# A change to a kernel

A Trainium2 kernel in raw Bass. Each change is traced through the code before it is run; then its result is given, and at the end why.

## The inputs

From the reference program:

~~~python
D_MODEL = 2048
BATCH = 1
SEQ = 256
DEPTH = 2
MIX_WIDTH = D_MODEL
MLSTM_WIDTH = MIX_WIDTH // 2
MLSTM_HEADS = 4
MLSTM_DV = MLSTM_WIDTH // MLSTM_HEADS
MLSTM_DK = MLSTM_DV // 2
MLSTM_CHUNK = 64
POOL_WIDTH = MIX_WIDTH - MLSTM_WIDTH
POOL_WINDOWS = (2, 4, 8, 16)
POOL_GROUP = POOL_WIDTH // len(POOL_WINDOWS)
EVEN_SIZES = (MLSTM_HEADS * MLSTM_DK, MLSTM_HEADS * MLSTM_DK, MLSTM_WIDTH, MLSTM_WIDTH, MLSTM_HEADS, MLSTM_HEADS, POOL_WIDTH)
EVEN_IN = sum(EVEN_SIZES)
GLA_HEADS = 4
GLA_DK_TOTAL = D_MODEL // 2
GLA_DV_TOTAL = D_MODEL
GLA_DK = GLA_DK_TOTAL // GLA_HEADS
GLA_DV = GLA_DV_TOTAL // GLA_HEADS
GLA_GATE_RANK = 16
GLA_TAU = 16.0
GLA_CHUNK = 32
ODD_SIZES = (GLA_DK_TOTAL, GLA_DK_TOTAL, GLA_DV_TOTAL, GLA_DV_TOTAL, GLA_GATE_RANK)
ODD_IN = sum(ODD_SIZES)
PEER_KEYS = 128
PEER_EXPERTS = PEER_KEYS * PEER_KEYS
PEER_HEADS = 8
PEER_QDIM = 256
PEER_HALF = PEER_QDIM // 2
PEER_TOPK = 16
PEER_BLOCK = 128
N_EVEN = (DEPTH + 1) // 2
N_ODD = DEPTH // 2
def setup_inputs(seed: int = 0) -> dict:
    key = jax.random.key(seed)
    ks = jax.random.split(key, 21)
    f32 = jnp.float32
    def nrm(k, shape, std):
        return jax.random.normal(k, shape, f32) * std
    def gain(k, shape):
        return 1.0 + 0.02 * jax.random.normal(k, shape, f32)
    return {
        'x': jax.random.normal(ks[0], (BATCH, SEQ, D_MODEL), f32),
        'e_norm': gain(ks[1], (N_EVEN, D_MODEL)),
        'e_w_in': nrm(ks[2], (N_EVEN, D_MODEL, EVEN_IN), D_MODEL ** -0.5),
        'e_b_igate': nrm(ks[3], (N_EVEN, MLSTM_HEADS), 0.1),
        'e_b_fgate': 3.0 + nrm(ks[4], (N_EVEN, MLSTM_HEADS), 0.5),
        'e_head_gain': gain(ks[5], (N_EVEN, MLSTM_WIDTH)),
        'e_w_pool': nrm(ks[6], (N_EVEN, len(POOL_WINDOWS), POOL_GROUP, POOL_GROUP), POOL_GROUP ** -0.5),
        'e_pool_scale': gain(ks[7], (N_EVEN, POOL_WIDTH)),
        'e_w_out': nrm(ks[8], (N_EVEN, MIX_WIDTH, D_MODEL), MIX_WIDTH ** -0.5),
        'o_norm': gain(ks[9], (N_ODD, D_MODEL)),
        'o_w_in': nrm(ks[10], (N_ODD, D_MODEL, ODD_IN), D_MODEL ** -0.5),
        'o_w_gate': nrm(ks[11], (N_ODD, GLA_GATE_RANK, GLA_DK_TOTAL), GLA_GATE_RANK ** -0.5),
        'o_b_gate': nrm(ks[12], (N_ODD, GLA_DK_TOTAL), 0.1),
        'o_head_gain': gain(ks[13], (N_ODD, GLA_DV_TOTAL)),
        'o_w_out': nrm(ks[14], (N_ODD, GLA_DV_TOTAL, D_MODEL), GLA_DV_TOTAL ** -0.5),
        'f_norm': gain(ks[15], (DEPTH, D_MODEL)),
        'f_w_q': nrm(ks[16], (DEPTH, D_MODEL, PEER_HEADS * PEER_QDIM), D_MODEL ** -0.5),
        'f_sub_keys': nrm(ks[17], (DEPTH, PEER_HEADS, 2, PEER_KEYS, PEER_HALF), PEER_HALF ** -0.5),
        'f_u': nrm(ks[18], (DEPTH, PEER_EXPERTS, D_MODEL), D_MODEL ** -0.5),
        'f_v': nrm(ks[19], (DEPTH, PEER_EXPERTS, D_MODEL), PEER_HEADS ** -0.5),
        'final_norm': gain(ks[20], (D_MODEL,)),
    }
def setup_inputs(seed=0):
    import zlib
    import numpy as np
    out = dict(_drawn_inputs(seed))
    spreads = {}
    factors = {'e_b_igate': 200.0, 'o_head_gain': 28.488, 'final_norm': 23.652}
    for name, (base, spread) in spreads.items():
        noise = np.random.default_rng([zlib.crc32(name.encode()), seed]).standard_normal(out[name].shape)
        drawn = base * np.exp(spread * noise) if base else spread * noise
        out[name] = jnp.asarray(drawn.astype(out[name].dtype))
    for name, factor in factors.items():
        out[name] = (out[name] * factor).astype(out[name].dtype)
    return out
~~~

## The kernel

This version passes the check below. Parts that the changes do not touch are left out, as marked.

~~~python
from contextlib import ExitStack
import concourse.bass as bass
import numpy as np
from concourse import mybir
F32 = mybir.dt.float32
F32R = mybir.dt.float32r
BF16 = mybir.dt.bfloat16
U32 = mybir.dt.uint32
ALU = mybir.AluOpType
ACT = mybir.ActivationFunctionType
AX = mybir.AxisListType
P = 128
D = 2048
T = 256
TB = T // P
KB = D // P
# ... lines 17 to 25 left out
N_KEYS = 128
HEADS = 8
TOPK = 16
ITEMS = TB * HEADS
PARTS = 2
HALF = N_KEYS // PARTS
SC_TOKENS = 32
SC_TURNS = T // SC_TOKENS
WPARTS = 3
PIECES = 8
PIECE = KB * T // PIECES
SC_FIRST = HALF // 4 + 1
COEFFS = 2 * HALF + (N_KEYS - HALF)
SLAB = 1024
RING = 4
# ... lines 41 to 55 left out
XT, HT = 0, 4096
# ... lines 57 to 65 left out
def decoder_kernel(nc, xT, dense0, dense1, u0, u1, v_tab, keys, gains, gates_in, w_pool, inv_count,
                   w_glow, w_gate, out):
    ctx = ExitStack()
    with ctx:
        def sb(name, shape, dt=F32):
            return ctx.enter_context(nc.sbuf_tensor(name, shape, dt))
        def S(name):
# ... lines 73 to 80 stand in the diff
        w_hi = sb("w_hi", [P, RING, SLAB], F32R)
        gain = sb("gain", [P, 128])
        gbias = sb("gbias", [P, 2])
        ones = sb("ones", [P, P])
        iota = sb("iota", [P, P])
        ident = sb("ident", [P, P])
# ... lines 87 to 93 stand in the diff
        rstd = sb("rstd", [P, T])
        e12_base = nc.sbuf_base
        e12 = sb("e12", [P, 2, ITEMS, TOPK])
# ... lines 97 to 102 stand in the diff
        ps = ctx.enter_context(nc.psum_tensor("ps", [P, 8, 512], F32))
        s_x = [S(f"s_x{c}") for c in range(4)]
        s_landed = [S(f"s_landed{s}") for s in range(RING)]
        s_gain = S("s_gain")
        s_consts = S("s_consts")
        s_spill = S("s_spill")
        s_reload = S("s_reload")
# ... lines 110 to 112 left out
        s_lo = S("s_lo")
        s_used = S("s_used")
        s_evac = S("s_evac")
# ... lines 116 to 160 left out
        s_att = S("s_att")
        s_o_ps = S("s_o_ps")
        s_o = S("s_o")
        s_osq = S("s_osq")
        s_silu = S("s_silu")
        s_sc_ps = S("s_sc_ps")
        s_sc = S("s_sc")
# ... lines 168 to 173 stand in the diff
        s_hot1 = S("s_hot1")
        s_hot2 = S("s_hot2")
        s_hot_free = S("s_hot_free")
        s_g = S("s_g")
        s_chi = S("s_chi")
        s_clo = S("s_clo")
        def at(o, n, k=None):
            a = big[:, o:o + n]
            return a if k is None else a.rearrange("p (k t) -> p k t", k=k)
        def pool_bank(j):
            return ps[:, (5, 6, 7, 2)[j // 2], T * (j % 2):T * (j % 2) + T]
# ... lines 185 to 187 left out
        def o_sum(h):
            return ps[:, 5 + h % 2, 0:T]
# ... lines 190 to 198 left out
        def sc_turns(layer, part):
            return (layer * PARTS + part) * SC_TURNS
        def bank(b, n=512, k=None):
            a = ps[:, b, 0:n]
            return a if k is None else a.rearrange("p (k t) -> p k t", k=k)
        def banks(b, nb):
            return ps[:, b:b + nb, :].rearrange("p b n -> p (b n)")
# ... lines 206 to 210 left out
        SQ_TILES = {0: 4, 1: KB, 2: 4, 3: KB, 4: 4}
        SQ0 = {k: sum(SQ_TILES[j] for j in range(k)) for k in range(5)}
        CHUNKS = KB // 2
# ... lines 214 to 216 left out
        def _(sp):
# ... lines 218 to 220 left out
            def load(slot, n, src, wait=True):
                if wait:
                    sp.wait_ge(s_used, n - (RING - 1))
                sp.dma_start(w_raw[:, slot, :], src).then_inc(s_landed[slot], 16)
            for layer, (dense, u) in enumerate(((dense0, u0), (dense1, u1))):
# ... lines 226 to 233 left out
                with sp.Fori(0, 2 * N_KEYS // RING) as i:
# ... lines 235 to 243 left out
                with sp.Fori(HALF // 4, N_KEYS // 4) as i:
# ... lines 245 to 252 left out
        def _(pool):
# ... lines 254 to 262 left out
            pool.dma_start(wg[:, :, 0:4], gates_in[:, 0:KB, 0:4]).then_inc(s_consts, 16)
            pool.dma_start(wg[:, :, 32:36], gates_in[:, 0:KB, 4:8]).then_inc(s_consts, 16)
            pool.dma_start(gbias[0:4, :], gates_in[0:4, KB, 0:2]).then_inc(s_consts, 16)
# ... lines 266 to 274 left out
            step(pool.memset(tri01[:, :], 1.0))
            step(pool.affine_select(out=tri01[:, 0:P], in_=tri01[:, 0:P], compare_op=ALU.is_ge, fill=0.0,
# ... lines 277 to 298 left out
            pool.wait_ge(s_evac, BLOCK0["o", 0])
            step(pool.tensor_tensor(tiles(E_S2, 0), tiles(E_PT, 0), tiles(E_PT, 0, 1), ALU.add))
            step(pool.tensor_tensor(tiles(E_S4, 2), tiles(E_S2, 2), tiles(E_S2, 2, 2), ALU.add))
            step(pool.tensor_tensor(tiles(E_S2, 4), tiles(E_S4, 4), tiles(E_S4, 4, 4), ALU.add))
            step(pool.tensor_tensor(tiles(E_S4, 6), tiles(E_S2, 6), tiles(E_S2, 6, 8), ALU.add))
# ... lines 304 to 328 left out
            def add_squares(k, tiles):
                for j in range(1, tiles):
                    pool.wait_ge(s_sq, SQ0[k] + (j if SQ_TILES[k] == KB else j // 4) + 1)
                    first = at(HT, T) if j == 1 else rstd[:, :]
# ... lines 333 to 336 left out
            for layer in range(2):
# ... lines 338 to 340 left out
                pool.wait_ge(s_evac, BLOCK0["wq", layer])
                for c in range(PIECES):
                    pool.wait_ge(s_used, SLAB0["wq", layer] + 3 * c + 1)
# ... lines 344 to 356 left out
                for c in range(PIECES):
                    pool.wait_ge(s_used, SLAB0["vt", layer] + HALF + KB + 4 * c)
                    pool.dma_start(at(XT + PIECE * c, PIECE), spill[:, PIECE * c:PIECE * (c + 1)]).then_inc(s_reload, 16)
                add_squares(2 * layer + 2, KB // 2)
                if layer == 0:
                    pool.wait_ge(s_used, SLAB0["qk", 1])
# ... lines 363 to 366 left out
        def _(act):
# ... lines 368 to 373 left out
            def hi(slot, n):
                act.wait_ge(s_landed[slot], (n // RING + 1) * 16 if isinstance(n, int) else (n - slot) * 4 + 16)
                act.activation(w_hi[:, slot, :], w_raw[:, slot, :], ACT.Copy).then_inc(s_hi, 1)
# ... lines 377 to 410 left out
            def block_to(name, layer, o, func=ACT.Copy, width=T, skip=0, scale=1.0, hi_part=None):
                n0 = SLAB0[name, layer]
                turnwise = [0]
                def evac(b):
                    if isinstance(b, int):
                        par = b % 2
                        dst = at(o + skip + b * width, T)
                    else:
                        par = 1 - turnwise[0] % 2
                        turnwise[0] += 1
                        dst = big[:, bass.ds(b * width + (o + skip), T)]
                    act.wait_ge(s_used, b * 2 + (n0 + 2))
                    act.activation(dst, bank(par, T), func, scale=scale).then_inc(s_evac, 1)
                return evac
            def v_groups(layer, ngroups, o, row):
                n0 = SLAB0["v", layer]
                for g in range(ngroups):
# ... lines 428 to 435 left out
                    def evac(g=g):
                        act.wait_ge(s_used, n0 + 8 * g + 8)
                        for tb in range(TB):
                            act.activation(at(o + row * tb + 512 * g, 512), bank(3 + 2 * (g % 2) + tb),
                                           ACT.Copy).then_inc(s_vevac, 1)
# ... lines 441 to 443 left out
            def norm(k, fill, n0=None):
                act.wait_ge(s_sum, k + 1)
                act.activation(stdv[:, :], bank(2, T), ACT.Sqrt, bias=epst[:, 0:1], scale=1.0 / D).then_inc(s_std, 1)
# ... lines 447 to 451 left out
            def out_squares(layer):
                n0, b0 = SLAB0["out", layer], BLOCK0["out", layer]
                def sq(b):
                    act.wait_ge(s_evac, b + (b0 + 1))
                    if isinstance(b, int):
                        src, dst = at(XT + b * T, T), at(HT + b * T, T)
                    else:
                        src, dst = big[:, bass.ds(b * T + XT, T)], big[:, bass.ds(b * T + HT, T)]
                    act.activation(dst, src, ACT.Square).then_inc(s_sq, 1)
# ... lines 461 to 477 left out
            def chunk_hi(c):
                act.activation(act_hi_t[:, 2 * c:2 * c + 2, :], at(HT + 512 * c, 512, 2), ACT.Copy).then_inc(s_ahi, 1)
# ... lines 480 to 483 left out
            def even():
# ... lines 485 to 514 left out
                def pooled(tiles):
                    for j in tiles:
                        act.wait_ge(s_pool_ps, j // 2 * 2 + 2)
                        act.activation(at(HT + T * j, T), pool_bank(j), ACT.Copy,
# ... lines 519 to 534 left out
                act.wait_ge(s_used, SLAB0["out", 0] - 1)
# ... lines 536 to 543 left out
            def odd():
                n0 = SLAB0["qk", 1]
                for c in range(4):
                    if c == 2:
                        hi(0, n0)
                        hi(1, n0 + 1)
# ... lines 550 to 555 left out
                act.activation(big[0:G_RANK, O_GLT:O_GLT + T], ps[0:G_RANK, 7, 0:T], ACT.Copy).then_inc(s_gl, 1)
# ... lines 557 to 578 left out
                for b in range(KB):
# ... lines 580 to 590 left out
                def v_evac(g):
                    act.wait_ge(s_used, SLAB0["v", 1] + 8 * g + 8)
                    for tb in range(TB):
                        act.activation(at(O_V + 2048 * tb + 512 * g, 512), bank(V_BANKS[g % 2][tb]),
                                       ACT.Copy).then_inc(s_vevac, 1)
                def o_evac(h):
                    act.wait_ge(s_o_ps, h + 1)
                    act.activation(at(O_KE + 1024 * h, 1024), banks(O_BANK, 2), ACT.Square).then_inc(s_osq, 1)
                    act.activation(at(HT + 1024 * h, 1024), banks(O_BANK, 2), ACT.Copy).then_inc(s_o, 1)
                act.wait_ge(s_evac, BLOCK0["out", 1])
                for g in range(G_HEADS):
                    for q in range(8):
                        if g and q == 0:
                            v_evac(g - 1)
                        if g == G_HEADS - 1 and q == 6:
                            act.wait_ge(s_used, SLAB0["out", 1] - 2)
# ... lines 607 to 619 left out
                        hi(n % RING, n)
# ... lines 621 to 625 left out
            def experts(layer):
# ... lines 627 to 630 left out
                def q_evac(b):
                    if isinstance(b, int):
                        par = b % 2
                    else:
                        par = 1 - q_turn[0] % 2
                        q_turn[0] += 1
                    act.wait_ge(s_used, b * 2 + (qbase + 2))
                    if not (isinstance(b, int) and b < 2 and layer == 0):
                        act.wait_ge(s_sc_ps, b + 16 * layer)
                    act.activation(at(K_QS + T * par, T), bank(par, T), ACT.Copy).then_inc(s_evac, 1)
                s_turn = [0]
                def sc_save(q):
                    if isinstance(q, int):
                        if q < 0:
                            return
                        par, head = q % 2, q // 2
                        act.wait_ge(s_sc_ps, 16 * layer + q + 2)
                        act.activation(sc[:, :, head, par, :], bank(2 + par, T, TB), ACT.Copy).then_inc(s_sc, 1)
                    else:
                        par = s_turn[0] % 2
                        s_turn[0] += 1
                        act.wait_ge(s_sc_ps, q + (16 * layer + 2))
                        src = big[:, bass.ds(q * P + K_SC, 2048 + P)]
                        dst = src.rearrange("p (a n) -> p a n", n=P)[:, 0:17:16, :]
                        act.activation(dst, bank(2 + par, T, TB), ACT.Copy).then_inc(s_sc, 1)
# ... lines 656 to 676 stand in the diff
                act.activation(cv[:, :, :], cv[:, :, :], ACT.Exp).then_inc(s_cexp, 1)
                with act.Fori(ITEMS, N_KEYS // 4) as i:
# ... lines 679 to 684 stand in the diff
                def c_hi(block_, buf):
                    src = at(block_ * T, T) if isinstance(block_, int) else big[:, bass.ds(block_ * T, T)]
# ... lines 687 to 692 stand in the diff
                for s in range(4, 8):
                    hi(s % 4, vbase + s)
                    c_hi(s, s)
                for h in range(2):
                    with act.Fori(1 - h, HALF // 8) as i:
                        for s in range(8):
                            hi(s % 4, i * 8 + (vbase + HALF * h + s))
                            c_hi(i * 8 + s, s)
                act.wait_ge(s_g, SC_TURNS * 8 * (layer + 1) + 4)
                with act.Fori(HALF // 4, N_KEYS // 4) as i:
                    for s in range(8):
                        hi(s % 4, i * 8 + (vbase + s))
# ... lines 705 to 715 left out
        def _(dve):
# ... lines 717 to 721 left out
            def lo(slot, n):
                dve.wait_ge(s_hi, n + 1)
                dve.tensor_tensor(w_lo[:, slot, :], w_raw[:, slot, :], w_hi[:, slot, :].bitcast(F32),
                                  ALU.subtract).then_inc(s_lo, 1)
            def ahead(n0):
                for s in range(RING):
                    lo(s, n0 + s)
            def stream(name, layer, nslabs):
                n0 = SLAB0[name, layer]
                with dve.Fori(1, nslabs // RING) as i:
                    for s in range(RING):
                        lo(s, i * RING + (n0 + s))
            def v_groups(layer, ngroups):
                n0 = SLAB0["v", layer]
                for g in range(ngroups):
                    for s in range(8):
                        if g or s >= 4:
                            lo(s % 4, n0 + 8 * g + s)
            def residual(layer):
                n0 = SLAB0["out", layer]
                def add(b, par):
                    dve.wait_ge(s_used, b * 2 + (n0 + 2))
                    dst = at(XT + b * T, T) if isinstance(b, int) else big[:, bass.ds(b * T + XT, T)]
                    dve.tensor_tensor(dst, dst, bank(par, T), ALU.add).then_inc(s_evac, 1)
                add(0, 0)
                with dve.Fori(1, KB // 2) as i:
                    lo(0, i * 4 + n0)
                    lo(1, i * 4 + (n0 + 1))
                    add(i * 2 - 1, 1)
                    lo(2, i * 4 + (n0 + 2))
                    lo(3, i * 4 + (n0 + 3))
                    add(i * 2, 0)
                lo(0, n0 + 32)
                lo(1, n0 + 33)
                add(KB - 1, 1)
            def next_two(name, layer, b):
                n = SLAB0[name, layer] + 2 * b + 4
                lo(n % RING, n)
                lo((n + 1) % RING, n + 1)
            def chunk_lo(fill, c):
                dve.wait_ge(s_ahi, CHUNKS * fill + c + 1)
                dve.tensor_tensor(act_lo_t[:, 2 * c:2 * c + 2, :], at(HT + 512 * c, 512, 2),
                                  act_hi_t[:, 2 * c:2 * c + 2, :].bitcast(F32), ALU.subtract).then_inc(s_alo, 1)
            def norm(k, fill, n0=None):
# ... lines 766 to 778 left out
                if n0 is not None:
                    lo(2, n0 + 2)
                    lo(3, n0 + 3)
            def even():
                dve.wait_ge(s_gain, 16)
                lo(0, 0)
                lo(1, 1)
# ... lines 786 to 792 left out
                chain(dve.tensor_scalar(rows(0), ps[0:4, 7, 0:T], gbias[0:4, 0:1], None, ALU.add))
                chain(dve.tensor_scalar(rows(3), ps[32:36, 7, 0:T], gbias[0:4, 1:2], None, ALU.add))
# ... lines 795 to 800 left out
                chain(dve.tensor_tensor_scan(rows(3), rows(1), rows(2), 0.0, ALU.add, ALU.add))
# ... lines 802 to 804 left out
                dve.tensor_tensor(rows(1), rows(0), rows(3), ALU.add).then_inc(s_rows, 1)
                v_groups(0, 2)
                ahead(SLAB0["p", 0])
                def masked(h):
                    dve.wait_ge(s_d_ps, h + 1)
                    dve.tensor_tensor(at(E_PE + 384 * h, 384), bank(3 + h % 2, 384), at(E_MASK, 384),
                                      ALU.add).then_inc(s_dm, 1)
                def weights(h):
# ... lines 813 to 815 left out
                    dve.scalar_tensor_tensor(out=pe_h, in0=bank(5 + h % 2, 384), scalar=M_DK ** -0.5, in1=pe_h,
                                             op0=ALU.mult, op1=ALU.mult).then_inc(s_s, 1)
                def output(h):
                    dve.wait_ge(s_num_ps, h + 1)
                    chain(dve.tensor_copy(stdv[:, :], ps[:, 2, 0:T]))
                    chain(dve.scalar_tensor_tensor(out=rstd[:, :], in0=stdv[:, :], scalar=-1.0, in1=stdv[:, :],
                                                   op0=ALU.mult, op1=ALU.max))
                    chain(dve.tensor_tensor(rstd[:, :], rstd[:, :], ps[:, 2, T:2 * T], ALU.max))
                    chain(dve.reciprocal(stdv[:, :], rstd[:, :]))
                    dve.tensor_tensor(at(HT + 2048 + 512 * h, 512, 2), bank(7, 512, 2),
# ... lines 826 to 838 left out
                def gated(h):
                    dve.wait_ge(s_evac, BLOCK0["o", 0] + 2 * h + 2)
# ... lines 841 to 861 left out
            def odd():
# ... lines 863 to 865 left out
                def biased(r):
                    dve.wait_ge(s_pre_ps, r + 1)
                    for j in range(4 * r, 4 * r + 4):
                        b = 7 if j % 4 < 2 else 2
                        ins = dve.tensor_scalar(at(O_KE + T * j, T), ps[:, b, T * (j % 2):T * (j % 2) + T],
                                                gain[:, G_BG + j:G_BG + j + 1], None, ALU.add)
# ... lines 872 to 882 left out
                def decay_sum(js):
                    for j in js:
                        ins = dve.tensor_tensor_scan(at(O_B + T * j, T), at(O_KE + T * j, T), rstd[:, :], 0.0,
                                                     ALU.add, ALU.add)
# ... lines 887 to 904 left out
                def causal():
                    dve.wait_ge(s_att_ps, T // G_SUB + 1)
                    for hp in range(2):
                        dve.tensor_tensor(at(O_ATT + 512 * hp, 512, 2), bank(3 + hp, 512, 2),
                                          tri01[:, :].unsqueeze(1).broadcast_to([P, 2, T]), ALU.mult).then_inc(s_att, 1)
                        dve.tensor_tensor(at(O_ATT + 1024 + 512 * hp, 512, 2)[:, :, P:T],
                                          bank(5 + hp, 512, 2)[:, :, P:T],
                                          tri01[:, 0:P].unsqueeze(1).broadcast_to([P, 2, P]), ALU.mult).then_inc(s_att, 1)
# ... lines 913 to 917 left out
                for b in range(KB):
# ... lines 919 to 921 left out
                def head(h, half):
                    r = at(O_B + T * h, T)
                    if half == 0:
# ... lines 925 to 927 left out
                    for c in (2 * h + half,):
# ... lines 929 to 935 left out
                for g in range(G_HEADS):
                    for q in range(8):
# ... lines 938 to 945 left out
                        lo(n % RING, n)
# ... lines 947 to 968 left out
            def topk_steps(i):
# ... lines 970 to 977 left out
                yield lambda: tk_chain(dve.tensor_tensor(
                    c0.rearrange("p (i j) -> p i j", i=TOPK),
                    sv[:, 0, :].unsqueeze(2).broadcast_to([P, TOPK, TOPK]),
                    sv[:, 1, :].unsqueeze(1).broadcast_to([P, TOPK, TOPK]), ALU.add))
# ... lines 982 to 1000 left out
                    de = e12[:, :, bass.ds(i, 1), :].rearrange("p c a k -> p c (a k)")
                    dc = cv[:, bass.ds(i, 1), :].rearrange("p a k -> p (a k)")
                yield lambda: tk_chain(dve.tensor_reduce(de, pick.rearrange("p (c k j) -> p c k j", c=2, j=TOPK), AX.X, ALU.add))
                yield lambda: tk_chain(dve.tensor_copy(dc, tv))
            def experts(layer):
                norm(2 * layer + 1, FILL["k", layer], SLAB0["wq", layer])
                stream("wq", layer, 32)
# ... lines 1008 to 1013 stand in the diff
                        dve.sem_clear(s_tk)
# ... lines 1015 to 1039 stand in the diff
                for c in range(WPARTS):
                    chain(dve.tensor_copy(jw[:, c, :], rstd[:, :]))
                    if c < WPARTS - 1:
                        chain(dve.tensor_tensor(rstd[:, :], rstd[:, :], jw[:, c, :], ALU.subtract))
                def spread(part, i, k):
                    dve.wait_ge(s_hot_free, i * 8 + (sc_turns(layer, part) * 8 + 2 * (k + 1) + 2))
                    grid = at(HALF * T * part, HALF * T).rearrange("p (e t) -> p t e", t=T)
                    t0 = i * SC_TOKENS + 8 * k
                    dst = grid[:, t0:t0 + 8, :] if isinstance(i, int) else grid[:, bass.ds(t0, 8), :]
                    dve.tensor_tensor(dst, dst, bank(4 + k, 512, 8), ALU.mult).then_inc(s_g, 1)
                def scatter(part, i, s, first=False):
# ... lines 1051 to 1053 left out
                    elif s in (0, 2) and not first:
# ... lines 1055 to 1060 left out
                                      num[:, 0, :].unsqueeze(2).broadcast_to([P, 4, HALF]),
                                      ALU.is_equal).then_inc(s_key1, 1)
                    dve.tensor_tensor(hot2[:, b:b + 4, :], iota[:, :].unsqueeze(1).broadcast_to([P, 4, P]),
                                      num[:, 1, :].unsqueeze(2).broadcast_to([P, 4, P]),
                                      ALU.is_equal).then_inc(s_hot2, 1)
                def scatter_rest(part):
                    for k in (2, 3):
# ... lines 1068 to 1087 stand in the diff
                def c_lo(block_, m, buf):
                    dve.wait_ge(s_chi, m + 1)
                    src = at(block_ * T, T) if isinstance(block_, int) else big[:, bass.ds(block_ * T, T)]
                    dve.tensor_tensor(act_lo_t[:, buf, :], src, act_hi_t[:, buf, :].bitcast(F32),
                                      ALU.subtract).then_inc(s_clo, 1)
                m0 = COEFFS * layer
                scatter(1, 0, 0, first=True)
# ... lines 1095 to 1100 stand in the diff
                scatter(1, 0, 3, first=True)
                dve.wait_ge(s_evac, BLOCK0["u", layer] + N_KEYS)
                for s in range(4, 8):
                    lo(s % 4, vbase + s)
                    c_lo(s, m0 + s, s)
                    scatter(1, 0, s, first=True)
                with dve.Fori(1, SC_TURNS) as i:
                    for s in range(8):
                        lo(s % 4, i * 8 + (vbase + s))
                        c_lo(i * 8 + s, i * 8 + (m0 + s), s)
                        scatter(1, i, s)
                scatter_rest(1)
                with dve.Fori(0, HALF // 8) as i:
                    for s in range(8):
                        lo(s % 4, i * 8 + (vbase + HALF + s))
                        c_lo(i * 8 + s, i * 8 + (m0 + HALF + s), s)
                with dve.Fori(HALF // 4, N_KEYS // 4) as i:
                    for s in range(8):
                        lo(s % 4, i * 8 + (vbase + s))
# ... lines 1120 to 1122 left out
                for c in range(4):
                    if c == 2 and layer == 0:
                        lo(0, SLAB0["qk", 1])
                        lo(1, SLAB0["qk", 1] + 1)
                    dve.wait_ge(s_used, vbase + 2 * N_KEYS - (4 if c < 2 else 0))
                    x = at(XT + 1024 * c, 1024)
                    dve.tensor_tensor(x, x, banks(2 * c, 2), ALU.add).then_inc(s_yadd, 1)
# ... lines 1130 to 1135 left out
        def _(pe):
# ... lines 1137 to 1140 left out
            def half_block(slot, n, b, half, fill=None):
                pe.wait_ge(s_lo, n + 1)
                for k in range(8):
                    kb = 8 * half + k
                    if fill is not None and kb % 2 == 0:
                        pe.wait_ge(s_alo, CHUNKS * fill + kb // 2 + 1)
                    c = slice(P * k, P * (k + 1))
                    ins = three(ps[:, b, 0:T], w_hi[:, slot, c], w_lo[:, slot, c], act_hi_t[:, kb, :],
                                act_lo_t[:, kb, :], start=kb == 0, stop=kb == KB - 1)
                ins.then_inc(s_used, 1)
            def gemm(name, layer, nblocks, fill=None, between=None, strict=False, opening=None):
                n0, b0 = SLAB0[name, layer], BLOCK0[name, layer]
                def blk(i, par, first=False):
                    if first and strict:
                        pe.wait_ge(s_evac, b0)
                    elif not (isinstance(i, int) and b0 + 2 * i + par < 2):
                        pe.wait_ge(s_evac, i * 2 + (b0 + par - 1))
                    for half in range(2):
                        s = 2 * par + half
                        half_block(s, i * 4 + (n0 + s), par, half, fill if first and par == 0 else None)
# ... lines 1161 to 1176 left out
            def v_groups(layer, ngroups):
                n0 = SLAB0["v", layer]
                for g in range(ngroups):
                    if g >= 2:
                        pe.wait_ge(s_vevac, 4 * layer + 2 * (g - 1))
                    for q in range(8):
                        pe.wait_ge(s_lo, n0 + 8 * g + q + 1)
                        for k in range(2):
                            kb = 2 * q + k
                            c = slice(512 * k, 512 * (k + 1))
                            for tb in range(TB):
                                t = slice(P * tb, P * (tb + 1))
                                out = ps[:, 3 + 2 * (g % 2) + tb, :]
                                pe.matmul(out, act_lo_t[:, kb, t], w_hi[:, q % 4, c], start=kb == 0, stop=False)
                                pe.matmul(out, act_hi_t[:, kb, t], w_lo[:, q % 4, c], start=False, stop=False)
                                ins = pe.matmul(out, act_hi_t[:, kb, t], w_hi[:, q % 4, c], start=False,
                                                stop=kb == KB - 1)
                        ins.then_inc(s_used, 1)
            def norm_sum(k, tiles=range(0)):
                if k:
                    pe.wait_ge(s_acc, k)
                    ins = pe.matmul(ps[:, 2, 0:T], ones[:, :], rstd[:, :], start=True, stop=not tiles)
                for j in tiles:
                    if j % 4 == 0:
                        pe.wait_ge(s_sq, SQ0[k] + j // 4 + 1)
                    ins = pe.matmul(ps[:, 2, 0:T], ones[:, :], at(HT + T * j, T), start=j == 0, stop=j == KB - 1)
                ins.then_inc(s_sum, 1)
            def even():
                pe.wait_ge(s_pool, 1)
                norm_sum(0, range(KB))
# ... lines 1207 to 1210 left out
                for j in range(KB):
                    ins = pe.matmul(ps[0:WG_W, 7, 0:T], wg[:, j, :], at(HT + T * j, T), start=j == 0, stop=j == KB - 1)
# ... lines 1213 to 1216 left out
                def scores(h):
                    if h == 0:
                        pe.wait_ge(s_rows, 1)
                        pe.wait_ge(s_vevac, 4)
                        pe.wait_ge(s_evac, BLOCK0["p", 0])
                    if h >= 2:
                        pe.wait_ge(s_dm, h - 1)
                    for o, s, t0 in ((0, 0, 0), (T, P, P)):
                        out = ps[:, 3 + h % 2, o:o + T - t0]
# ... lines 1226 to 1230 left out
                    for o, s, t0 in ((0, 0, 0), (T, P, P)):
                        ins = pe.matmul(ps[:, 5 + h % 2, o:o + T - t0], at(E_K + T * h + s, P),
                                        at(E_Q + T * h + t0, T - t0), start=True, stop=True)
                    ins.then_inc(s_s_ps, 1)
                def outputs(h):
# ... lines 1236 to 1241 left out
                    for vt in range(2):
                        v = [at(E_V + 1024 * sb_ + 256 * h + P * vt, P) for sb_ in range(2)]
                        pe.matmul(ps[:, 7, T * vt:T * vt + T], v[0], w[:, 0:T], start=True, stop=True)
                        pe.matmul(ps[:, 7, T * vt + P:T * vt + T], v[1], w[:, T:384], start=False, stop=False,
                                  skip_group_check=True)
                    pe.matmul(ps[:, 2, 0:T], ones[:, :], w[:, 0:T], start=True, stop=True)
                    pe.matmul(ps[:, 2, P:T], ones[:, :], w[:, T:384], start=False, stop=False, skip_group_check=True)
                    pe.matmul(ps[:, 2, T:2 * T], sel[:, h, 0:P], rows(5), start=True, stop=True).then_inc(s_num_ps, 1)
# ... lines 1250 to 1266 left out
                def blocks(name, beside):
                    b0, n0 = BLOCK0[name, 0], SLAB0[name, 0]
                    for b in range(8):
                        pe.wait_ge(s_evac, b0 + b - 1)
                        for half in range(2):
                            half_block((2 * b + half) % 4, n0 + 2 * b + half, b % 2, half)
# ... lines 1273 to 1281 left out
            def odd():
                gemm("qk", 1, 16, fill=FILL["h", 1])
                pe.wait_ge(s_consts, 16 * (N_CONSTS + 2))
                for j in range(KB):
                    ins = pe.matmul(ps[0:G_RANK, 7, 0:T], at(O_WGL + G_RANK * j, G_RANK), at(HT + T * j, T),
                                    start=j == 0, stop=j == KB - 1)
                ins.then_inc(s_gl_ps, 1)
                def gate(r):
# ... lines 1290 to 1292 left out
                    for j in range(4 * r, 4 * r + 4):
                        b = 7 if j % 4 < 2 else 2
                        ins = pe.matmul(ps[:, b, T * (j % 2):T * (j % 2) + T],
# ... lines 1296 to 1298 left out
                for b in range(3, 7):
                    for o in range(0, 512, P):
                        pe.matmul(ps[:, b, o:o + P], zrow[0:1, :], zrow[0:1, :], start=True, stop=True)
                def group(g):
                    if g == 2:
                        pe.wait_ge(s_ke, 5)
                        for j in range(8):
                            c = T * (j // 2 % 2) + P
                            ins = pe.matmul(ps[:, 3 + j // 4, c:c + P], at(O_KX, 1024, 8)[:, j, :],
# ... lines 1308 to 1313 left out
                    for j in range(8):
                        c = T * (j // 2 % 2) + G_SUB * g
                        ins = pe.matmul(ps[0:n, 3 + 2 * sb_ + j // 4, c:c + G_SUB], ke[:, j, 0:n],
# ... lines 1317 to 1319 left out
                for b in range(KB):
                    pe.wait_ge(s_evac, BLOCK0["r", 1] + b - 1)
                    for half in range(2):
                        half_block((2 * b + half) % 4, r0 + 2 * b + half, b % 2, half)
# ... lines 1324 to 1328 left out
                def o_head(h):
# ... lines 1330 to 1333 left out
                    for vt in range(4):
# ... lines 1335 to 1337 left out
                        pe.matmul(ps[:, b, o:o + T], v[0], w[0], start=True, stop=True)
                        ins = pe.matmul(ps[:, b, o + P:o + T], v[1], w[1][:, P:T], start=False, stop=False,
                                        skip_group_check=True)
# ... lines 1341 to 1349 left out
                pe.wait_ge(s_evac, BLOCK0["out", 1])
                v0 = SLAB0["v", 1]
                for g in range(G_HEADS):
                    if g >= 2:
                        pe.wait_ge(s_vevac, 4 + 2 * (g - 1))
                    for q in range(8):
                        pe.wait_ge(s_lo, v0 + 8 * g + q + 1)
                        for k in range(2):
                            kb = 2 * q + k
                            c = slice(512 * k, 512 * (k + 1))
                            for tb in range(TB):
                                t = slice(P * tb, P * (tb + 1))
                                out = bank(V_BANKS[g % 2][tb])
                                pe.matmul(out, act_lo_t[:, kb, t], w_hi[:, q % 4, c], start=kb == 0, stop=False)
                                pe.matmul(out, act_hi_t[:, kb, t], w_lo[:, q % 4, c], start=False, stop=False)
                                ins = pe.matmul(out, act_hi_t[:, kb, t], w_hi[:, q % 4, c], start=False,
                                                stop=kb == KB - 1)
                        ins.then_inc(s_used, 1)
# ... lines 1368 to 1371 left out
                def opening():
                    n0 = SLAB0["out", 1]
                    def part(slot, b, kbs):
                        pe.wait_ge(s_lo, n0 + slot + 1)
                        for kb in kbs:
                            if kb % 2 == 0:
                                pe.wait_ge(s_alo, CHUNKS * FILL["y", 1] + kb // 2 + 1)
                            c = slice(P * (kb % 8), P * (kb % 8 + 1))
                            ins = three(ps[:, b, 0:T], w_hi[:, slot, c], w_lo[:, slot, c], act_hi_t[:, kb, :],
                                        act_lo_t[:, kb, :], start=kb == 0, stop=kb == KB - 1)
                        return ins
                    part(0, 0, range(8)).then_inc(s_used, 1)
# ... lines 1384 to 1388 left out
                    part(1, 0, range(12, 16)).then_inc(s_used, 2)
                    part(3, 1, range(12, 16)).then_inc(s_used, 1)
                gemm("out", 1, 16, opening=opening)
                norm_sum(3)
            def experts(layer):
                pe.wait_ge(s_keys, 16 * (layer + 1))
                def key_scores(q, par=None):
                    par = q % 2 if par is None else par
                    pe.wait_ge(s_evac, q + (BLOCK0["wq", layer] + 1))
                    if not (isinstance(q, int) and q < 2):
                        pe.wait_ge(s_sc, q + 16 * layer)
                    rhs = at(K_KEYS + P * q, P) if isinstance(q, int) else big[:, bass.ds(q * P + K_KEYS, P)]
                    for tb in range(TB):
                        ins = pe.matmul(ps[:, 2 + par, P * tb:P * (tb + 1)], at(K_QS + T * par + P * tb, P), rhs,
                                        start=True, stop=True)
# ... lines 1404 to 1415 stand in the diff
                    if s != 3:
                        return
                    pe.wait_ge(s_slots, layer + 1)
                    for c in range(2):
                        for tb in range(TB):
                            pe.transpose(ps[:, 3, T * c + P * tb:T * c + P * (tb + 1)],
                                         e12[:, c, HEADS * tb:HEADS * (tb + 1), :].rearrange("p h k -> p (h k)"),
                                         ident[:, :])
                    for tb in range(TB):
                        ins = pe.transpose(ps[:, 4, P * tb:P * (tb + 1)],
# ... lines 1426 to 1428 left out
                def scatter(part, i, s):
# ... lines 1430 to 1434 left out
                    for x in range(4):
                        t = 4 * (s % 2) + x
                        for c in range(WPARTS):
                            ins = pe.matmul(ps[:, 4 + s // 2, HALF * t:HALF * (t + 1)], hot2[:, t, :],
                                            hot1[:, t, c, :], start=c == 0, stop=c == WPARTS - 1)
                    ins.then_inc(s_hot_free, 1)
                with pe.Fori(0, SC_FIRST - 1) as i:
                    u_turn(i)
                u_turn(SC_FIRST - 1, slots)
                with pe.Fori(0, SC_TURNS) as i:
                    u_turn(i + SC_FIRST, lambda s: scatter(0, i, s))
                with pe.Fori(SC_FIRST + SC_TURNS, N_KEYS // 4) as i:
                    u_turn(i)
                def open_banks(first):
                    for b in range(first, first + 4):
                        pe.matmul(ps[:, b, 0:2], zrow[0:1, :], zrow[0:1, 0:2], start=True, stop=False,
                                  skip_group_check=True)
                v0, m0 = SLAB0["vt", layer], COEFFS * layer
                def v_slab(i, s, half, buf):
                    pe.wait_ge(s_lo, i * 8 + (v0 + s + 1))
                    for k in range(8):
                        j = 8 * half + k
                        c = slice(P * k, P * (k + 1))
                        ins = three(ps[:, j // 2, T * (j % 2):T * (j % 2) + T], w_hi[:, s % 4, c],
                                    w_lo[:, s % 4, c], act_hi_t[:, buf, :], act_lo_t[:, buf, :],
                                    skip_group_check=True)
                    ins.then_inc(s_used, 1)
                pe.wait_ge(s_evac, ub + N_KEYS)
                open_banks(0)
                with pe.Fori(0, SC_TURNS) as i:
# ... lines 1465 to 1468 left out
                pe.wait_ge(s_g, SC_TURNS * 8 * (layer + 1) + 4)
                open_banks(4)
                with pe.Fori(SC_TURNS, 2 * SC_TURNS) as i:
# ... lines 1472 to 1479 left out
                with pe.Fori(HALF // 4, N_KEYS // 4) as i:
                    rest(i)
                pe.wait_ge(s_yadd, 4 * layer + 2)
                norm_sum(2 * layer + 2, range(8, KB))
# ... lines 1484 to 1489 left out
def lay_out(x, e_norm, e_w_in, e_b_igate, e_b_fgate, e_head_gain, e_w_pool, e_pool_scale, e_w_out,
# ... lines 1491 to 1498 left out
    def table(u):
        return u.reshape(N_KEYS, P, 2, 8, P).transpose(0, 2, 4, 3, 1).reshape(2 * N_KEYS, P, SLAB)
# ... lines 1501 to 1512 left out
    gates = np.zeros((P, KB + 1, 8), we.dtype)
    gates[:, 0:KB, :] = we[:, 3072:3080].reshape(KB, P, 8).transpose(1, 0, 2)
    gates[0:4, KB, 0] = e_b_igate[0]
    gates[0:4, KB, 1] = e_b_fgate[0]
    inv = np.stack([1.0 / np.minimum(np.arange(1, T + 1), w) for w in POOL_WINDOWS]).astype(np.float32)
    return {
        "xT": a(x[0].T.reshape(KB, P, T).transpose(1, 0, 2)),
# ... lines 1520 to 1524 left out
        "w_glow": a(wo[:, 6144:6160].reshape(KB, P, G_RANK).transpose(1, 0, 2).reshape(P, KB * G_RANK)),
        "w_gate": a(o_w_gate[0]),
    }
def kernel(**inputs):
# ... lines 1529 to 1533 left out
    out = nc.dram_tensor("out_0", (P, KB, T), F32, kind="ExternalOutput").ap()
# ... lines 1535 to 1538 left out
~~~

## The check

Each version is built for the chip and then run in the instruction-level simulator with its race detector on. The run must end, and the outputs must be finite and agree with the reference within bounds. A version can fail by a data race, a semaphore race, a deadlock, NaN or inf, wrong values, a read of memory that it has not written, or a refusal by the build. The simulator fills memory that was never written with NaN and refuses most reads of bytes that still belong to an earlier tile.

## Change 1, to the kernel above

~~~diff
--- before.py
+++ after.py
@@ -73,8 +73,9 @@
             return ctx.enter_context(nc.semaphore(name))
         spill = nc.dram_tensor("x_spill", (P, KB * T), F32).ap()
         big = sb("big", [P, 32768])
-        act_hi_t = sb("act_hi_t", [P, KB, T], F32R)
-        act_lo_t = sb("act_lo_t", [P, KB, T], F32R)
+        acts = sb("acts", [P, KB, 2, T], F32R)
+        act_lo_t = acts[:, :, 0, :]
+        act_hi_t = acts[:, :, 1, :]
         ring_base = nc.sbuf_base
         w_raw = sb("w_raw", [P, RING, SLAB])
         w_lo = nc.alloc_sbuf_tensor_at("w_lo", [P, RING, SLAB], F32R, offset=ring_base)
@@ -87,7 +88,7 @@
         zrow = sb("zrow", [1, P])
         epst = sb("epst", [P, 1])
         credit = sb("credit", [1, 2])
-        tri01 = sb("tri01", [P, T])
+        tri01 = sb("tri01", [P, T], BF16)
         stdv_base = nc.sbuf_base
         stdv = sb("stdv", [P, T])
         key1 = nc.alloc_sbuf_tensor_at("key1", [P, 8, HALF], BF16, offset=stdv_base)
@@ -97,6 +98,7 @@
         cv = sb("cv", [P, ITEMS, TOPK])
         hot1 = nc.alloc_sbuf_tensor_at("hot1", [P, 8, WPARTS, HALF], BF16, offset=e12_base)
         hot2 = sb("hot2", [P, 8, P], BF16)
+        usum = sb("usum", [P, 2, T])
         csum = sb("csum", [P, ITEMS])
         jt = sb("jt", [P, 2, T])
         jw = sb("jw", [P, WPARTS, T], BF16)
@@ -168,6 +170,8 @@
         s_cvs = S("s_cvs")
         s_cexp = S("s_cexp")
         s_slots = S("s_slots")
+        s_ulo = S("s_ulo")
+        s_usum = S("s_usum")
         s_jt_ps = S("s_jt_ps")
         s_jt = S("s_jt")
         s_key1 = S("s_key1")
@@ -656,21 +660,30 @@
                 stream("wq", layer, 16, q_evac, after=sc_save)
                 ahead(SLAB0["u", layer])
                 ubase = SLAB0["u", layer]
-                def ge(b, par, first=False):
+                def u_low(b, par):
                     act.wait_ge(s_used, b * 2 + (ubase + 2))
+                    act.activation(usum[:, par, :], bank(par, T), ACT.Copy).then_inc(s_ulo, 1)
+                def ge(b, par):
+                    act.wait_ge(s_usum, b + (N_KEYS * layer + 1))
                     dst = at(b * T, T) if isinstance(b, int) else big[:, bass.ds(b * T, T)]
-                    act.activation(dst, bank(par, T), ACT.Gelu).then_inc(s_evac, 1)
+                    act.activation(dst, usum[:, par, :], ACT.Gelu).then_inc(s_evac, 1)
                 act.wait_ge(s_spill, 16 * PIECES * (layer + 1))
+                u_low(0, 0)
+                hi(0, ubase + 4)
                 ge(0, 0)
-                for s in range(4):
-                    hi(s, ubase + 4 + s)
-                    if s % 2:
-                        ge(s // 2 + 1, (s // 2 + 1) % 2)
+                hi(1, ubase + 5)
+                u_low(1, 1)
+                hi(2, ubase + 6)
+                ge(1, 1)
+                hi(3, ubase + 7)
+                u_low(2, 0)
                 def u_turn(i):
                     for s in range(8):
                         hi(s % 4, i * 8 + (ubase + s))
                         if s % 2:
-                            ge(i * 4 + (s // 2 - 1), (s // 2 + 1) % 2)
+                            u_low(i * 4 + (s // 2 - 1), (s // 2 + 1) % 2)
+                        else:
+                            ge(i * 4 + (s // 2 - 2), s // 2 % 2)
                 with act.Fori(1, ITEMS) as i:
                     u_turn(i)
                 act.wait_ge(s_cvs, layer + 1)
@@ -679,6 +692,7 @@
                     u_turn(i)
                 vbase = SLAB0["vt", layer]
                 hi(0, vbase)
+                ge(N_KEYS - 2, 0)
                 hi(1, vbase + 1)
                 act.wait_ge(s_g, SC_TURNS * 4 * (2 * layer + 1) + 4)
                 act.wait_ge(s_used, vbase - 1)
@@ -687,6 +701,7 @@
                     act.activation(act_hi_t[:, buf, :], src, ACT.Copy).then_inc(s_chi, 1)
                 for b in range(4):
                     c_hi(b, b)
+                u_low(N_KEYS - 1, 1)
                 ge(N_KEYS - 1, 1)
                 hi(2, vbase + 2)
                 hi(3, vbase + 3)
@@ -1008,6 +1023,14 @@
                 ubase = SLAB0["u", layer]
                 ahead(ubase)
                 dve.wait_ge(s_sc, 16 * (layer + 1) + 1)
+                def u_add(b, par):
+                    dve.wait_ge(s_ulo, b + (N_KEYS * layer + 1))
+                    dve.tensor_tensor(usum[:, par, :], ps[:, par, T:2 * T], usum[:, par, :],
+                                      ALU.add).then_inc(s_usum, 1)
+                def lo_add(i, s):
+                    lo(s % 4, i * 8 + (ubase + s))
+                    if s % 2:
+                        u_add(i * 4 + (s // 2 - 1), (s // 2 + 1) % 2)
                 def u_turn(i, slabs, with_topk):
                     steps = list(topk_steps(i)) if with_topk else []
                     if with_topk:
@@ -1015,25 +1038,26 @@
                         tk_count[0] = 0
                     per = -(-len(steps) // len(slabs))
                     for s in slabs:
-                        lo(s % 4, i * 8 + (ubase + s))
+                        lo_add(i, s)
                         for _ in range(per):
                             if steps:
                                 steps.pop(0)()
+                u_add(0, 0)
                 u_turn(0, range(4, 8), True)
                 with dve.Fori(1, ITEMS) as i:
                     u_turn(i, range(8), True)
                 chain(dve.tensor_copy(csum[:, :], cv[:, :, 0:1].rearrange("p i k -> p (i k)")))
                 dve.tensor_tensor(cv[:, :, :], cv[:, :, :], csum[:, :].unsqueeze(2).broadcast_to([P, ITEMS, TOPK]),
                                   ALU.subtract).then_inc(s_cvs, 1)
-                lo(0, ubase + 8 * ITEMS)
-                lo(1, ubase + 8 * ITEMS + 1)
+                lo_add(ITEMS, 0)
+                lo_add(ITEMS, 1)
                 dve.wait_ge(s_cexp, layer + 1)
                 chain(dve.tensor_reduce(csum[:, :], cv[:, :, :], AX.X, ALU.add))
                 chain(dve.reciprocal(csum[:, :], csum[:, :]))
                 dve.tensor_tensor(cv[:, :, :], cv[:, :, :], csum[:, :].unsqueeze(2).broadcast_to([P, ITEMS, TOPK]),
                                   ALU.mult).then_inc(s_slots, 1)
                 for s in range(2, 8):
-                    lo(s % 4, ubase + 8 * ITEMS + s)
+                    lo_add(ITEMS, s)
                 dve.wait_ge(s_jt_ps, layer + 1)
                 dve.tensor_copy(jt[:, :, :].rearrange("p c t -> p (c t)"), bank(3))
                 chain(dve.tensor_copy(rstd[:, :], bank(4, T)))
@@ -1068,20 +1092,20 @@
                         spread(part, SC_TURNS - 1, k)
                 dve.wait_ge(s_evac, BLOCK0["u", layer] + HALF)
                 for s in range(8):
-                    lo(s % 4, ubase + 8 * SC_FIRST + s)
+                    lo_add(SC_FIRST, s)
                     scatter(0, 0, s, first=True)
                 with dve.Fori(1, SC_TURNS) as i:
                     for s in range(8):
-                        lo(s % 4, i * 8 + (ubase + 8 * SC_FIRST + s))
+                        lo_add(i + SC_FIRST, s)
                         scatter(0, i, s)
                 for s in range(4):
-                    lo(s, ubase + 8 * (SC_FIRST + SC_TURNS) + s)
+                    lo_add(SC_FIRST + SC_TURNS, s)
                 scatter_rest(0)
                 for s in range(4, 8):
-                    lo(s % 4, ubase + 8 * (SC_FIRST + SC_TURNS) + s)
+                    lo_add(SC_FIRST + SC_TURNS, s)
                 with dve.Fori(SC_FIRST + SC_TURNS + 1, N_KEYS // 4) as i:
                     for s in range(8):
-                        lo(s % 4, i * 8 + (ubase + s))
+                        lo_add(i, s)
                 vbase = SLAB0["vt", layer]
                 lo(0, vbase)
                 lo(1, vbase + 1)
@@ -1095,6 +1119,7 @@
                 scatter(1, 0, 1, first=True)
                 for b in range(4):
                     c_lo(b, m0 + b, b)
+                u_add(N_KEYS - 1, 1)
                 lo(2, vbase + 2)
                 lo(3, vbase + 3)
                 scatter(1, 0, 2, first=True)
@@ -1404,12 +1429,22 @@
                     ins.then_inc(s_sc_ps, 1)
                 gemm("wq", layer, 16, fill=FILL["k", layer], between=key_scores, strict=True)
                 ub, u0_ = BLOCK0["u", layer], SLAB0["u", layer]
+                def u_half(slot, n, b, half):
+                    pe.wait_ge(s_lo, n + 1)
+                    for k in range(8):
+                        kb = 8 * half + k
+                        c = slice(P * k, P * (k + 1))
+                        pe.matmul(ps[:, b, :], w_hi[:, slot, c], acts[:, kb, :, :].rearrange("p a t -> p (a t)"),
+                                  start=kb == 0, stop=False, skip_group_check=True)
+                        ins = pe.matmul(ps[:, b, T:2 * T], w_lo[:, slot, c], acts[:, kb, 1, :], start=False,
+                                        stop=kb == KB - 1, skip_group_check=True)
+                    ins.then_inc(s_used, 1)
                 def u_turn(i, after=None):
                     for b in range(4):
                         pe.wait_ge(s_evac, i * 4 + (ub + b - 1))
                         for half in range(2):
                             s = 2 * b + half
-                            half_block(s % 4, i * 8 + (u0_ + s), b % 2, half)
+                            u_half(s % 4, i * 8 + (u0_ + s), b % 2, half)
                             if after:
                                 after(s)
                 def slots(s):
~~~

### Trace

1. Hunks, in order.
 - `acts` [P,16,2,256] F32R replaces two tensors; `act_lo_t` and `act_hi_t` become strided views.
 - `tri01` becomes BF16.
 - `usum` [P,2,256] fp32 is new.
 - Semaphores `s_ulo` and `s_usum` are new.
 - ACT: `ge` splits into `u_low` (bank par, columns 0:T, into `usum`) and `ge` (Gelu of `usum` into `big`); the u loop and its tail are re-ordered.
 - DVE: `u_add` and `lo_add` are new; every u-phase `lo` becomes `lo_add`; `u_add(127,1)` goes after the four `c_lo`.
 - PE: `u_half` replaces `half_block` in the u phase, writing all 512 columns of banks 0 and 1.

2. Space. Bytes per partition: big 131072, acts 32768, w_raw 16384 (w_lo aliased), w_hi 16384: 196608. gain 512, gbias 8, ones, iota and ident 1536: 198664. zrow 512, epst 4, credit 8, tri01 512: 199700. stdv 1024 (key1 aliased, 8·64·2 = 1024), rstd 1024, e12 2048, cv 1024: 204820. hot1 is aliased over e12 and cv, 3072 bytes, still adjacent. hot2 2048, usum 2048, csum 64, jt 2048, jw 1536: 212564. The Trainium skill gives about 208 KiB usable. That leaves about 250; rounding gbias, epst and credit to 32 bytes costs 76 more. It fits, and only because `tri01` shrank by 512.

3. `tri01` in BF16 holds only 0.0 and 1.0, both exact. The printed consumer is `causal`, a DVE tensor_tensor with one PSUM fp32 input and one SBUF bf16 input, and fp32 out in SBUF. That is one PSUM input, as the Trainium skill's PSUM page requires. Pool's `memset` and in-place `affine_select`, which fill `tri01`, are printed too; further users, if any, are in left-out lines.

4. Views. `act_hi_t[:, 2 * c:2 * c + 2, :]` is [P,2,256] with step 512 and unit inner step; the bitcast keeps 4 bytes. `acts[:, kb, :, :].rearrange("p a t -> p (a t)")` is 512 contiguous elements, low half first. Writers remain `chunk_hi` and `chunk_lo`, whose fill the wq gemm waits out through `s_alo` before any u turn.

5. Arithmetic. `pe.matmul(ps[:, b, :], w_hi..., acts...)` puts hi·lo in columns 0:256 and hi·hi in 256:512. The second matmul adds lo·hi into 256:512. `u_add` sums the two halves: the same three products as `three`. The start at kb == 0 of half 0 covers the whole bank, so every column's bit is set before the second matmul accumulates. Half 1 starts at kb = 8, so start is False there. A moving size of 512 and a 2 KiB output are at their limits, not past them.

6. Is a bank overwritten while DVE still reads it? Block B waits `s_evac >= ub + B - 1`, so `ge` of blocks 0..B-2 is done. `ge(B-2)` waits `s_usum` B-1, incremented by the `u_add` that read the bank, which itself waited for `u_low` through `s_ulo`. So PE enters bank B%2 after both readers, and the ACT and DVE reads of one bank never overlap. The first u block waits ub-1, i.e. wq block 14 out of bank 0; block 1 waits wq block 15. Closed.

7. ACT order. Prologue: u_low 0, ge 0, u_low 1, ge 1, u_low 2. Turn i: s=0 ge(4i-2,0), s=1 u_low(4i-1,1), s=2 ge(4i-1,1), s=3 u_low(4i,0), s=4 ge(4i,0), s=5 u_low(4i+1,1), s=6 ge(4i+1,1), s=7 u_low(4i+2,0). Turn 1 starts with ge 2 and u_low 3; turn 31 ends with u_low 126; the tail gives ge 126, u_low 127, ge 127. Each index occurs once, with the right parity. `usum[par]` for B is written after ge(B-2): u_low(B) waits `s_used` for PE's block B, which itself waited `s_evac` for ge(B-2); and DVE's earlier write was waited for by that same ge.

8. DVE order. u_add 0, then turn 0 with slabs 4..7 gives blocks 1 (s=5) and 2 (s=7). Turns 1..15 give 3..62. `lo_add(ITEMS, ...)`, turn 16, gives 63..66; turn 17 is `SC_FIRST`; 18..24 are the Fori; 25 is split in two; 26..31 end at 126; then 127. The counts of `s_ulo` and `s_usum` follow, with layer base 128.

9. Can the new ACT-DVE loop block? ACT turn i: hi(8i), ge(4i-2), hi(8i+1), u_low(4i-1), hi(8i+2), ge(4i-1). DVE: lo(8i-1), u_add(4i-2), lo(8i), lo(8i+1), u_add(4i-1). ge(4i-2) needs u_add(4i-2), which needs no hi beyond 8i-1. u_low(4i-1) needs slab 8i-1 used; PE's block 4i-1 needs ge(4i-3), issued in the previous turn. ge(4i-1) needs u_add(4i-1), behind lo(8i+1), whose hi is already issued. No cycle. At the start, DVE's `s_sc` wait precedes u_add 0; the sc saves are handed to ACT's `stream`, which precedes u_low 0.

10. Middle. After turn 15 ACT waits `s_cvs` with u_low 62 already issued; DVE finishes u_add 62 and raises it. DVE's u_add 63 needs u_low 63 in turn 16, after the Exp, and the next wait, `s_cexp`, is that same Exp. `s_slots` follows, and PE's wait for it is after slab 3 of turn 16, while u_add 63 needs only slab 127. u_add 66, before the `s_jt_ps` wait, needs slab 133; PE reaches it since `s_slots` is up.

11. Scatter turns. For turn I, u_add(4I) at s=3 needs slab 8I+1, behind PE's scatter s=0, which DVE issued two slabs before. u_add(4I-1) at s=1 needs slab 8I-1, behind the previous turn's scatter 6, also issued already. At `dve.wait_ge(s_evac, BLOCK0["u", layer] + HALF)` ge 63 needs only u_add 63, done in turn 16. Closed.

12. Tail. ACT: hi(vbase), ge 126, hi(vbase+1), waits, four `c_hi`, u_low 127, ge 127. DVE: lo(vbase), lo(vbase+1), four `c_lo`, u_add 127. `s_used >= vbase - 1` leaves only the last u slab, reading kb 8..15, while `c_hi` and `c_lo` write 0..3 of `acts`: disjoint in the interleaved layout too. u_add 127 waits for u_low 127, which ACT reaches after c_hi 3, so no circle arises. hi(vbase+2) comes after ge 127 and lo(vbase+2) after u_add 127. PE's `open_banks(0)` waits `ub + N_KEYS`, thus after u_add 127 read bank 1.

13. Operands. `u_add` takes one PSUM and one SBUF input at partition 0, in place and elementwise. Every hand-over of `usum` between engines has its own semaphore with a single producer, so no wait is met by other increments.

14. Weighing. No printed line fails. The riskiest access is DVE's read of `ps[:, par, T:2 * T]` against PE's block two later; `act.wait_ge(s_usum, ...)` in `ge`, ahead of `s_evac`, closes it. What remains is the tight SBUF total and unseen uses of `tri01` and the views. The forecast is a pass.

Verdict before the run: it passes the check (chance of passing: 85 in 100).

### Result

The version passed the check. It also gave the right result on a Trainium2 chip.

## Why change 1 passed

A near version deadlocked:

~~~text
DeadlockException: Deadlock detected!
simulate(): machine quiescent with 39 timeline(s) still parked — deadlock:
  core 0 I-14419: parked on SemWait { wait: SyncWait { sync_type: semaphore, id: 116, ant_name: Some("s_used"), wait_mode: sem_ge_reg, wait_value: None, wait_reg: Some("SP_tmp_163") }, receive_overhead_ns: 0 }
  core 0 I-2052: parked on SemWait { wait: SyncWait { sync_type: semaphore, id: 174, ant_name: Some("s_usum"), wait_mode: sem_ge_imm, wait_value: Some(128), wait_reg: None }, receive_overhead_ns: 8 }
[cut]
~~~

From that version to this one:

~~~diff
--- before.py
+++ after.py
@@ -1120,9 +1120,9 @@
                 for b in range(4):
                     c_lo(b, m0 + b, b)
+                u_add(N_KEYS - 1, 1)
                 lo(2, vbase + 2)
                 lo(3, vbase + 3)
                 scatter(1, 0, 2, first=True)
                 scatter(1, 0, 3, first=True)
-                u_add(N_KEYS - 1, 1)
                 dve.wait_ge(s_evac, BLOCK0["u", layer] + N_KEYS)
                 for s in range(4, 8):
~~~

The most fragile place is the hand-over from the u phase to the v phase. ACT runs `u_low(N_KEYS - 1, 1)`, then `ge(N_KEYS - 1, 1)`, and only then `hi(2, vbase + 2)`. That `ge` waits for `s_usum` at 127 + 128·0 + 1 = 128 in layer 0, which only `u_add(N_KEYS - 1, 1)` can bring. On DVE, `lo(2, vbase + 2)` waits on `s_hi` for exactly the `hi` that stands behind that `ge`. So `u_add(N_KEYS - 1, 1)` has to come before that `lo`, and here it does, straight after the four `c_lo`.

The near version put `u_add` after two `lo` and two `scatter`. DVE then stops at `lo(2, vbase + 2)` while ACT stops at `ge(127)`, each behind the other. The message shows the ACT side: I-2052 parked on `s_usum` with value 128. The DVE wait on `s_hi` is not in the uncut part, so that side is read from the code. The `s_used` wait of I-14419, with its `SP_tmp_163` register, is likely the SP load loop starving behind it.

The rule rests on the Trainium skill's PSUM page: the ScalarE and VectorE queues are strict FIFO, so a wait blocks every later increment on its queue.

Elsewhere, `ge` waits for `s_usum` before it raises `s_evac`, which holds PE off the bank until both halves are read.

The trace in hindsight. The forecast was right. Step 12 decided it: "hi(vbase+2) comes after ge 127 and lo(vbase+2) after u_add 127" is the order whose reversal deadlocked the near version. Step 14 ranked the PSUM read as riskiest instead of this tail.

Step 11 is false in one count: "which DVE issued two slabs before". The scatter of s=0 stands three slabs before the `u_add` of s=3; the order still holds.

The SBUF sum of step 2 recounts to 212564 bytes, about 250 under the limit before rounding, and the build settles that doubt. Step 7's turns and step 8's counts also recount. Step 3 left other uses of `tri01` to unseen lines; the run settles them for these inputs. Step 9 took the order of the sc saves from a left-out `stream`. Step 1's "every u-phase `lo` becomes `lo_add`" is too wide, since `ahead(ubase)` keeps plain `lo` for the first four u slabs, and step 4's list of writers omits `c_hi` and `c_lo`, which step 12 does treat; neither slip touches the verdict.

To carry over. When a stage is split over two engines that also feed each other in a ring, list each engine's queue across the phase change. Check that the increment one engine awaits is never queued behind a wait on something the other issues only later.
